# A change to a kernel

A Trainium2 kernel in raw Bass. Each change is traced through the code before it is run; then its result is given, and at the end why.

## The inputs

From the reference program:

~~~python
D_MODEL = 1024
BATCH = 1
SEQ = 512
DEPTH = 1
GDN_HEADS = 4
GDN_HEAD_DIM = 128
GDN_WIDTH = GDN_HEADS * GDN_HEAD_DIM
CONV_WIDTH = 4
CHUNK = 64
SWA_HEADS = 8
SWA_HEAD_DIM = 64
SWA_WIDTH = SWA_HEADS * SWA_HEAD_DIM
DILATED_PATTERNS = ((128, 1), (512, 4), (2048, 16))
NUM_BUCKETS = 32
MAX_DISTANCE = 2048
MIX_WIDTH = GDN_WIDTH + SWA_WIDTH
IN_SIZES = (GDN_WIDTH, GDN_WIDTH, GDN_WIDTH, GDN_WIDTH, GDN_HEADS, GDN_HEADS,
            SWA_WIDTH, SWA_WIDTH, SWA_WIDTH)
IN_COLS = sum(IN_SIZES)
D_FF = ((-(-8 * D_MODEL // 3)) + 255) // 256 * 256
RMS_EPS = 1e-6
DEPTH_2 = 2
GRID_W = 64
CTX_LEN = 256
HEAD_DIM = 64
Q_BLOCK = 128
ROPE_THETA = 10000.0
EPS = 1e-6
MIX_HALF = D_MODEL // 2
NA_HEADS = MIX_HALF // HEAD_DIM
NA_WIN_R = 8
NA_WIN_C = 16
DA_VDIM = 2 * HEAD_DIM
DA_HEADS = MIX_HALF // DA_VDIM
GQA_Q_HEADS = MIX_HALF // HEAD_DIM
GQA_KV_HEADS = GQA_Q_HEADS // 4
HY_WIDTH = MIX_HALF
HY_EMB_DIM = 33
HY_FILTER_ORDER = 64
HY_FAST_DECAY = 0.3
def setup_inputs(seed=0):
    out = dict(first_inputs(seed))
    for name, value in second_inputs(seed + 1).items():
        if name != "x":
            out[name + "_2"] = value
    return out
def setup_inputs(seed=0):
    import zlib
    import numpy as np
    out = dict(_drawn_inputs(seed))
    spreads = {}
    factors = {'ffn_conv_b_2': 7.279,
     'na_q_gain_2': 8.0,
     'na_k_gain_2': 8.0,
     'na_rpb_2': 64.0,
     'da_q_gain_2': 8.0,
     'da_k_gain_2': 8.0,
     'da_lambda_q1_2': 6.789,
     'da_lambda_k1_2': 5.757,
     'da_lambda_q2_2': 8.0,
     'da_lambda_k2_2': 8.0,
     'da_subln_gain_2': 4.798,
     'gqa_q_gain_2': 8.0,
     'gqa_k_gain_2': 8.0,
     'hy_conv_b_2': 4.462,
     'hy_b2_2': 2.732,
     'hy_freq_2': 8.0}
    for name, (base, spread) in spreads.items():
        noise = np.random.default_rng([zlib.crc32(name.encode()), seed]).standard_normal(out[name].shape)
        drawn = base * np.exp(spread * noise) if base else spread * noise
        out[name] = jnp.asarray(drawn.astype(out[name].dtype))
    for name, factor in factors.items():
        out[name] = (out[name] * factor).astype(out[name].dtype)
    return out
~~~

## The kernel

This version passes the check below. Parts that the changes do not touch are left out, as marked.

~~~python
import concourse.bass as bass
import numpy as np
from concourse import mybir
from concourse.alu_op_type import AluOpType as ALU
from contextlib import ExitStack
F32 = mybir.dt.float32
R32 = mybir.dt.float32r
ACT = mybir.ActivationFunctionType
AX = mybir.AxisListType
P = 128
D = 1024
DT = D // P
S = 512
CTX = 256
T = S + CTX
# ... lines 16 to 26 left out
EMB, ORDER = 33, 64
# ... lines 28 to 36 left out
SLOTS = 4
SPLITS = 2
CHUNKS = ((0, 6), (6, 8), (14, 8))
FFN_UNITS = 2 * FT + DT * len(CHUNKS)
LINE = 640
# ... lines 42 to 65 left out
STAGES = [
    "start", "norm1", "dil_project", "dil_attend", "gdn_project", "gdn_masks",
    "gdn_products", "gdn_invert", "gdn_apply", "gdn_scan", "gdn_out", "mix1_split", "mix1_out", "mix1_post", "norm2",
# ... lines 69 to 76 stand in the diff
    ("w_diff_qk", 8), ("w_diff_v", 4), ("w_na_qk", 8), ("w_na_v", 4), ("w_out_e", 8), ("w_ffn2", FFN_UNITS),
    ("w_gqa_qk", 5), ("w_gqa_v", 1), ("w_hy", 12), ("w_out_o", 8), ("w_ffn3", FFN_UNITS),
]
FIRST = {}
UNITS = 0
for _name, _n in STREAM:
    FIRST[_name] = UNITS
# ... lines 84 to 87 left out
        self.eng, self.own, self.n, self.at, self.per = eng, own, 0, None, 0
    def enter(self, at, per):
        self.at, self.per, self.begin = at, per, self.n
# ... lines 91 to 93 left out
        self.at = None
def link(e, ins):
    e.n += 1
    ins.then_inc(e.own, 1)
    e.eng.wait_ge(e.own, e.n if e.at is None else e.at * e.per + (e.n - e.per))
class Core:
    def __init__(self, nc, ctx, dram):
        self.nc, self.ctx, self.dram = nc, ctx, dram
        self.at = nc.sbuf_base + (-nc.sbuf_base) % 32
        self.x = self.place("x_res", DT * T).rearrange("p (t n) -> p t n", t=DT)
        h_at = self.at
        self.h_hi = self.place("act_hi", DT * T, R32).rearrange("p (t n) -> p t n", t=DT)
        self.h_flat = self.over(h_at, "act_place", DT * T)
        mix_at = self.at
        self.mix_flat = self.place("mix", DT * T)
# ... lines 109 to 111 left out
        self.big = self.place("big", 16384)
        self.lo1 = self.over(big_at + 4 * 12288, "act_lo_first", DT * S, R32).rearrange("p (t n) -> p t n", t=DT)
        self.lo2 = self.over(big_at + 4 * 9216, "act_lo_mixer", DT * T, R32).rearrange("p (t n) -> p t n", t=DT)
# ... lines 115 to 117 left out
        self.ring = self.place("ring", SLOTS * D).rearrange("p (s n) -> p s n", s=SLOTS)
        self.w_hi = self.place("w_hi", SPLITS * D, R32).rearrange("p (s n) -> p s n", s=SPLITS)
        self.w_lo = self.place("w_lo", SPLITS * D, R32).rearrange("p (s n) -> p s n", s=SPLITS)
        self.probs = self.place("probs", 2 * T).rearrange("p (s n) -> p s n", s=2)
        self.params = self.place("params", NPARAM)
        self.eps = self.par("eps")
        ada_at = self.at
        self.sq = self.place("sq", 2 * T).rearrange("p (s n) -> p s n", s=2)
        self.rstd = self.place("rstd", T)
        self.probs_t = self.place("probs_t", T)
        levels_at = max(self.at, ada_at + 4 * (5 * D - CCOL["levels"][1]))
# ... lines 129 to 134 stand in the diff
        self.mod = self.mod_flat.rearrange("p (l n s) -> p l n s", l=2, s=2)
        self.small = self.place("small", 128)
        self.ps = ctx.enter_context(nc.psum_tensor("ps", [P, 8 * 512], F32))
        self.sems = {}
        self.slot_landed = [self.sem(f"slot_landed_{i}") for i in range(SLOTS)]
        self.unit_done = self.sem("unit_done")
# ... lines 141 to 151 left out
    def over(self, at, name, cols, dtype=F32):
        return self.nc.alloc_sbuf_tensor_at(name, [P, cols], dtype, offset=at)[:, :]
# ... lines 154 to 157 left out
    def sem(self, name):
        if name not in self.sems:
            self.sems[name] = self.ctx.enter_context(self.nc.semaphore(name))
        return self.sems[name]
    def bank(self, b, n=512, off=0):
        return self.ps[:, b * 512 + off:b * 512 + off + n]
    def view(self, buf, off, *shape):
        n = int(np.prod(shape))
        ap = buf[:, off:off + n]
        if len(shape) == 2:
            ap = ap.rearrange("p (a b) -> p a b", a=shape[0])
        if len(shape) == 3:
            ap = ap.rearrange("p (a b c) -> p a b c", a=shape[0], b=shape[1])
        return ap
    def par(self, name, i=0, n=1):
        return self.params[:, COL[name][0] + i:COL[name][0] + i + n]
    def const(self, name, i=0, n=None):
        return self.consts[:, CCOL[name][0] + i:CCOL[name][0] + i + (n or P)]
    def after(self, eng, stage):
        eng.wait_ge(self.vector_stages, STAGES.index(stage) + 1)
        eng.wait_ge(self.scalar_stages, STAGES.index(stage) + 1)
    def slot_ready(self, eng, u, loop=None):
        more = 0 if loop is None else loop[0] * (16 * loop[1] // SLOTS)
        eng.wait_ge(self.slot_landed[u % SLOTS], more + 16 * (u // SLOTS + 1))
def stage_end(k, eng, sem, stage):
    eng.sem_inc(sem, 1)
# ... lines 184 to 196 left out
def unit_products(k, pe, buf, slot, hi, lo, blocks, widths, ready=None):
    for b in range(blocks):
# ... lines 199 to 201 left out
        col = 0
# ... lines 203 to 207 left out
def dense_tensor(k, pe, name, tiles, hi, lo, widths, evac, ready=None, nbuf=4, behind=None):
    v0 = FIRST[name]
    for j in range(tiles):
        if j >= nbuf:
            pe.wait_ge(evac, j - nbuf + 1)
        pe.wait_ge(k.lo_done, v0 + j + 1)
        unit_products(k, pe, j % nbuf, (v0 + j) % SPLITS, hi, lo, DT, widths, ready if j == 0 else None)
        if behind is not None:
            behind(j)
# ... lines 217 to 241 left out
def norm_square(k, s, name, t, src, n, sq=None):
# ... lines 243 to 251 left out
def norm_gather(k, v, name, t, n, sq=None):
    sq = k.sq if sq is None else sq
# ... lines 254 to 256 left out
def norm_root(k, s, name, n):
    s.eng.wait_ge(k.sem("norm_summed"), summed_before(name) + (1 if name in GATHERED else DT))
    if name in GATHERED:
        ins = s.eng.activation(k.small[:, 96:96 + n // P], k.bank(6, n // P), ACT.Sqrt, bias=k.eps)
    else:
        ins = s.eng.activation(k.rstd[:, 0:n], k.ps[:, 6 * 512:6 * 512 + n], ACT.Sqrt, bias=k.eps)
    ins.then_inc(k.sem("norm_rooted"), 1)
def norm_sum(k, pe, name, t, n, sq=None):
    sq = k.sq if sq is None else sq
# ... lines 266 to 268 left out
    last = pe.matmul(k.bank(6), k.const("ones_d"), sq[:, t % 2, 0:S], start=t == 0, stop=t == DT - 1)
    if n > S:
        last = pe.matmul(k.bank(7, n - S), k.const("ones_d"), sq[:, t % 2, S:n], start=t == 0, stop=t == DT - 1)
    last.then_inc(k.sem("norm_summed"), 1)
def norm_gathered_sum(k, pe, name, n, sq=None):
    sq = k.sq if sq is None else sq
# ... lines 275 to 278 left out
        last = pe.matmul(k.bank(6, 1, b), sq[:, 0, b * P:(b + 1) * P], k.const("ones_d")[:, 0:1], start=True, stop=True)
# ... lines 280 to 282 left out
        last = pe.matmul(k.ps[:, 2048 + b * P:2048 + (b + 1) * P], k.small[:, 104 + b:105 + b].broadcast_to([P, P]),
                         k.const("ident"), start=True, stop=True)
# ... lines 285 to 306 left out
def modulate_vector(k, v, name, lo, n):
    rstd = norm_rstd(k, v, name, n)
# ... lines 309 to 320 left out
def modulate_scalar(k, s, name, layer, shift0, n):
    norm_root(k, s, name, n)
    c0, bufs = DT * LOWERED.index(name), (k.sq[:, 0, 0:n], k.sq[:, 1, 0:n], k.probs[:, 0, 0:n])
    for t in range(DT):
        s.eng.wait_ge(k.sem("norm_scaled"), c0 + t + 1)
        for q, (a, b) in enumerate(((0, S), (S, n))):
            if b > a:
                ins = s.eng.activation(bufs[t % 3][:, a:b], bufs[t % 3][:, a:b], ACT.Identity,
# ... lines 329 to 333 left out
        self.k, self.name, self.tiles, self.values, self.units = k, name, tiles, values, units
# ... lines 335 to 440 left out
                    link(v, v.eng.tensor_tensor(k.probs_t[:, 0:S], k.bank(bank), k.const("sin", 0, S), ALU.mult))
                    link(v, v.eng.tensor_tensor(x[:, 0:S], x[:, 0:S], k.const("cos", 0, S), ALU.mult))
# ... lines 443 to 448 left out
    def __init__(self, k, pairs, third, before=None):
# ... lines 450 to 474 left out
        self.last = dict(pairs=self.nth(N), parted=self.first["parted"] + self.wide[N], mixed=self.first["mixed"] + joined,
                         scaled=self.first["scaled"] + 2 * N - joined, chunks=count["chunks"], act=count["act"], dve=count["dve"])
# ... lines 477 to 485 left out
        at = 2 * T * (p % 2)
        return self.k.pair_turned[:, at + a * P:at + b * P]
    def small(self, p, first, h):
        at = first + 2 * (p % 2) + h
# ... lines 490 to 554 left out
        def copy(p, first, end):
            for by, use, a, b, turned, _ in self.chunks[p][first:end]:
                if by == "act":
                    s.eng.wait_ge(self.turned, turned)
                    s.eng.copy(self.probs_turned(p, a, b), k.bank(self.turn_bank(use), (b - a) * P)).then_inc(self.copied[by], 1)
# ... lines 560 to 635 left out
    rstd = norm_rstd(k, v, name, S)
# ... lines 637 to 666 left out
    rstd = norm_rstd(k, v, name, S)
# ... lines 668 to 691 left out
        self.u0, self.ada, self.norm = FIRST[name], ada, norm
# ... lines 693 to 704 left out
        k, at = self.k, ADA * self.ada + n
# ... lines 706 to 720 left out
        k, at = self.k, ADA * self.ada + n
# ... lines 722 to 768 left out
def ffn_scalar(f, s):
    k, n = f.k, f.n
    for c, (m0, nm) in enumerate(CHUNKS):
# ... lines 772 to 776 left out
        def up(it, static):
            for a in range(2):
                m = it * 2 + (m0 + a)
                g = 2048 * a
                tmp = k.probs[:, a, 0:n]
# ... lines 782 to 809 left out
def ffn_vector(f, v):
    k, n = f.k, f.n
    for c, (m0, nm) in enumerate(CHUNKS):
        u = f.u0 + f.off(c)
        def up(it):
            for a in range(2):
                m = it * 2 + (m0 + a)
                g, val = 2048 * a, 2048 * a + 1024
                tmp = k.probs[:, a, :]
                if f.layer is not None:
                    v.eng.wait_ge(f.lin, m + 1)
                    for q, (lo, hi) in enumerate(f.parts):
# ... lines 822 to 824 left out
                        ins = v.eng.scalar_tensor_tensor(tmp[:, lo:hi - 1], k.ps[:, g + lo + 1:g + hi],
# ... lines 826 to 850 left out
        for j in range(DT):
            buf = 1024 * (j % 3)
            v.eng.wait_ge(k.unit_done, u + 2 * nm + j + 1)
            if f.layer is None:
                if c == 0:
                    ins = v.eng.tensor_copy(f.total[:, j, :], k.bank(2 * (j % 3)))
                else:
                    ins = v.eng.tensor_tensor(f.total[:, j, :], k.bank(2 * (j % 3)), f.total[:, j, :], ALU.add)
            else:
                for q, (a, b) in enumerate(f.parts):
                    ins = v.eng.scalar_tensor_tensor(k.x[:, j, a:b], k.ps[:, buf + a:buf + b],
# ... lines 862 to 968 left out
def gqa_project(k):
    q, key, val = gqa_views(k)
    return Projection(k, "w_gqa_qk", 5, "w_gqa_v", 1, P, val, 28, 8, turned=0, jobs=
                      [(q[:, t, 0:S], k.const("heads64"), k.par("gqa_q"), "eps_query", float(HD), True) for t in range(4)]
                      + [(key[:, 0, :], k.const("heads64"), k.par("gqa_k"), "eps", 1.0, True)])
# ... lines 974 to 995 stand in the diff
    return k.small[:, col:col + 16].rearrange("p (b h) -> p h b", h=GH)
def chunk_mat(k, n, blocks):
# ... lines 998 to 1015 left out
def start_scalar(k, s):
    s.eng.wait_ge(k.loaded, 32)
    s.eng.wait_ge(k.sem("lam_sums"), 1)
    s.eng.activation(k.small[:, 114:116], k.bank(7, 2), ACT.Exp).then_inc(k.sem("lam_exps"), 1)
    s.eng.wait_ge(k.sem("lam_exps"), 1)
def values_vector(k, v, name, units, dst, width, blocks):
    v.eng.wait_ge(k.unit_done, FIRST[name] + units)
    for b in range(blocks):
        link(v, v.eng.tensor_copy(dst[:, b, :], k.bank(b, width)))
def dil_project_tensor(k, pe):
    dense_tensor(k, pe, "w_dil_qk", 8, k.h_hi, k.lo1, (S,), k.sem("dil_project_evac"), (k.sem("norm_lo"), 0))
# ... lines 1027 to 1031 left out
        last = pe.matmul(k.ps[0:8, b * 512:b * 512 + n], k.consts[0:1, CCOL["ones"][0]:CCOL["ones"][0] + 8],
                         logs[:, off:off + n], start=False, stop=True)
# ... lines 1034 to 1042 left out
def dil_project_scalar(k, s):
    q, key, _, _ = dil_views(k)
    evac = k.sem("dil_project_evac")
    for j in range(8):
        s.eng.wait_ge(k.unit_done, FIRST["w_dil_qk"] + j + 1)
        split_ahead(k, s, FIRST["w_dil_qk"] + j + 1 + SPLITS)
        src = k.bank(2 * (j % 4))
# ... lines 1050 to 1058 left out
def gdn_project_tensor(k, pe):
# ... lines 1060 to 1063 left out
        last = products(pe, k.ps[0:GATES, 512:2 * 512], (k.w_hi[:, slot, w], k.w_lo[:, slot, w]),
                        (k.h_hi[:, b, 0:S], k.lo1[:, b, 0:S]), b == 0, b == DT - 1)
    last.then_inc(k.unit_done, 1)
    def behind(j):
# ... lines 1068 to 1075 left out
def gdn_project_scalar(k, s):
# ... lines 1077 to 1092 left out
    for j in range(16):
# ... lines 1094 to 1096 left out
        src = k.bank(2 * (j % 4))
# ... lines 1098 to 1107 left out
def gdn_project_vector(k, v):
    x = gdn_views(k)["qkvg"]
    v.eng.wait_ge(k.unit_done, FIRST["w_gdn_gates"] + 1)
    for j in range(12):
        gdn_gates_vector(k, v, j)
        v.eng.wait_ge(k.sem("gdn_lin"), j + 1)
        for back in (1, 2, 3):
            ins = v.eng.scalar_tensor_tensor(x[:, j, back:S], k.bank(2 * (j % 4), S - back), k.par("conv_w", 4 * j + 3 - back),
# ... lines 1116 to 1136 left out
        link(s, s.eng.activation(soft, soft, ACT.Exp, scale=-1.0))
        s.eng.activation(soft, soft, ACT.Ln, bias=k.par("one")[DECAYS]).then_inc(k.sem("gates_exp"), 1)
# ... lines 1139 to 1169 left out
        for row, at, bank in ((y, DECAYS, 1), (beta, slice(0, GH), 3)):
# ... lines 1171 to 1181 left out
        for bank, tile, left in ((0, 8 + h, "masks_v_left"), (1, 4 + h, "masks_k_left")):
# ... lines 1183 to 1207 left out
        link(v, v.eng.tensor_tensor(m["at"][:, blk, :], m["at"][:, blk, :], chunk_mat(k, UPTO, 4), ALU.mult))
# ... lines 1209 to 1227 left out
        for dst, src in ((m["a"][:, blk, :], small_bank(k, base)), (m["at"][:, blk, :], small_bank(k, base + 1)),
                         (m["egc"][:, h, :], k.bank(base + 2))):
# ... lines 1230 to 1373 left out
def gdn_scan_vector(k, v):
    m = gdn_views(k)
    for n in range(S // CHUNK):
        r = slice(CHUNK * (n % 2), CHUNK * (n % 2) + CHUNK)
        for h in range(GH):
            v.eng.wait_ge(k.sem("scan_read"), GH * n + h + 1)
            v.eng.tensor_tensor(m["v_new"][r, h, :], m["u"][r, 4 * h + n // 2, :], k.ps[r, (4 + h) * 512:(4 + h) * 512 + P],
                                ALU.subtract).then_inc(k.sem("scan_new"), 1)
        for h in range(GH):
            v.eng.wait_ge(k.sem("scan_added"), GH * n + h + 1)
            v.eng.scalar_tensor_tensor(m["state"][:, h, :], m["state"][:, h, :],
                                       m["egc"][:, h, CHUNK * n + CHUNK - 1:CHUNK * (n + 1)], k.bank(4 + h, P, P),
                                       ALU.mult, ALU.add).then_inc(k.sem("scan_state"), 1)
    v.eng.wait_ge(k.sem("scan_state"), GH * (S // CHUNK))
def gdn_out_scalar(k, s):
    s.eng.wait_ge(k.sem("scan_made"), 1)
    for h in range(GH):
        if h >= 2:
            s.eng.wait_ge(k.sem("gdn_out_sums"), h - 1)
        s.eng.activation(k.sq[:, h % 2, 0:S], k.bank(h), ACT.Square).then_inc(k.sem("gdn_out_squares"), 1)
    s.eng.wait_ge(k.sem("gdn_out_sums"), GH)
    s.eng.activation(k.small[:, 16:32], k.bank(4, 16), ACT.Sqrt, bias=k.eps).then_inc(k.sem("gdn_out_roots"), 1)
# ... lines 1396 to 1411 left out
def gdn_out_vector(k, v):
# ... lines 1413 to 1416 left out
    v.eng.reciprocal(k.small[:, 32:48], k.small[:, 16:32]).then_inc(k.sem("gdn_out_inverted"), 1)
# ... lines 1418 to 1423 left out
def mix1_out_vector(k, v):
    m = k.view(k.big, 0, DT, S)
    for j in range(DT):
        v.eng.wait_ge(k.unit_done, FIRST["w_out1"] + j + 1)
        v.eng.tensor_copy(m[:, j, :], k.bank(2 * (j % 3))).then_inc(k.sem("mix1_evac"), 1)
        v.eng.wait_ge(k.sem("mix1_evac"), j + 1)
        if j >= 2:
            norm_gather(k, v, "mix1_post", j - 1, S)
    norm_gather(k, v, "mix1_post", DT - 1, S)
# ... lines 1433 to 1468 stand in the diff
def hy_net_vector(k, v, n):
    r = slice(0, ORDER)
    arg, turns = k.probs[r, 1, 0:S], k.sq[r, 0, 0:S]
    v.eng.wait_ge(k.sem("hy_layer"), n + 1)
    link(v, v.eng.tensor_scalar(arg, k.ps[r, 512:512 + S], k.par("hy_b", n)[r], k.par("hy_freq")[r], ALU.add, ALU.mult))
    link(v, v.eng.tensor_scalar(turns, arg, 1.0 / (2.0 * np.pi), ROUND, ALU.mult, ALU.add))
    link(v, v.eng.tensor_scalar(turns, turns, ROUND, None, ALU.subtract))
# ... lines 1476 to 1585 stand in the diff
    d = k.dram
    for half, landed in enumerate(k.x_loaded):
        tiles = slice(half * DT // 2, (half + 1) * DT // 2)
        sp.dma_start(k.x[:, tiles, 0:S], d["x"][:, tiles, :]).then_inc(landed, 16)
    sp.dma_start(k.params[:, :], d["params"]).then_inc(k.loaded, 16)
    early, late = CCOL["levels"][1], CCOL["na_mask"][0]
    sp.dma_start(k.consts[:, early:late], d["consts"][:, early:late]).then_inc(k.loaded, 16)
    for name, n in STREAM:
        u0 = FIRST[name]
        def load(a, it=0):
# ... lines 1596 to 1602 stand in the diff
                    load(a, it)
        for a in range(looped * SLOTS, n):
            if name == "w_out_e" and a == SLOTS + SPLITS:
                k.after(sp, "na_project")
                for t in (1, 2, 3):
                    load_na_bias(k, sp, t)
# ... lines 1609 to 1614 stand in the diff
                    .then_inc(k.sem("dil_bias"), 16)
            load(a)
            if u0 + a == SLOTS - 1:
                for dst, src in ((k.consts[:, 0:early], d["consts"][:, 0:early]),
                                 (k.consts[:, late:NCONST], d["consts"][:, late:NCONST]), (k.x[:, :, S:T], d["ctx"])):
                    sp.dma_start(dst, src).then_inc(k.loaded_late, 16)
    k.after(sp, "ffn3")
    sp.dma_start(d["out"], k.x[:, :, 0:S]).then_inc(k.sem("out_written"), 16)
    sp.wait_ge(k.sem("out_written"), 16)
def gpsimd_program(k, pool):
    def lower(a, it=0):
        pool.wait_ge(k.hi_done, it * SLOTS + (a + 1))
        pool.tensor_tensor(k.w_lo[:, a % SPLITS, :], k.ring[:, a % SLOTS, :], k.w_hi[:, a % SPLITS, :].bitcast(F32),
                           ALU.subtract).then_inc(k.lo_done, 1)
# ... lines 1629 to 1637 left out
    done = 0
    for stage, values, units in (("dil", "w_dil_v", 4), ("diff", "w_diff_v", 4), ("na", "w_na_v", 4),
                                 ("gqa", "w_gqa_v", 1)):
        lower_units(done, FIRST[values] + units + SPLITS)
        done = FIRST[values] + units + SPLITS
        k.pairs[stage].gpsimd(pool)
    lower_units(done, UNITS)
def load_distance_tables(k, act):
    hot, d = k.sem("dil_tables"), k.dram
    act.dma_start(k.big[0:BUCKETS, 10240:10240 + LINE], d["buckets"]).then_inc(hot, 16)
    act.dma_start(k.big[0:BUCKETS, 10880:10888], d["rel_bias"]).then_inc(hot, 16)
    act.dma_start(k.big[0:1, 10888:10888 + LINE], d["log_counts"]).then_inc(hot, 16)
def load_na_bias(k, sp, t):
    wide = 2 * GRID_W - 1
    for h in (2 * t, 2 * t + 1):
        for a in range(2):
# ... lines 1654 to 1668 stand in the diff
    norm_gathered_sum(k, pe, "norm1", S)
    dil_project_tensor(k, pe)
    k.after(pe, "dil_project")
# ... lines 1672 to 1689 left out
    dense_tensor(k, pe, "w_out1", DT, k.h_hi, k.mix_lo, (S,), k.sem("mix1_evac"), mix_lower("mix1"), nbuf=3)
# ... lines 1691 to 1703 left out
    dense_tensor(k, pe, "w_out_e", DT, k.h_hi, k.mix_lo, (S, CTX), k.sem("mix_e_evac"), mix_lower("mix_e"), nbuf=3)
    norm_gathered_sum(k, pe, "mod_f0", T)
    ffn_tensor(Ffn(k, "w_ffn2", 0, T, 1, "mod_a1"), pe, norm_lo("mod_f0"))
    gqa_project(k).tensor(pe, k.lo2, norm_lo("mod_a1"))
# ... lines 1708 to 1721 stand in the diff
    norm_gathered_sum(k, pe, "mod_f1", S)
    ffn_tensor(Ffn(k, "w_ffn3", 1, S, None, None), pe, norm_lo("mod_f1"))
def scalar_program(k, act):
    s = Serial(act, k.sem("scalar_own"))
    end = lambda stage: stage_end(k, act, k.scalar_stages, stage)
# ... lines 1727 to 1786 left out
    ffn_scalar(Ffn(k, "w_ffn2", 0, T, 1, "mod_a1"), s)
    end("ffn2")
    modulate_scalar(k, s, "mod_a1", 1, 0, T)
# ... lines 1790 to 1808 stand in the diff
    along_scalar(k, s, "w_out_o", k.sem("mix_o_evac"), "mod_f1", k.x, S)
    end("mix_o_out")
# ... lines 1811 to 1814 left out
def vector_program(k, dve):
    v = Serial(dve, k.sem("vector_own"))
    end = lambda stage: stage_end(k, dve, k.vector_stages, stage)
# ... lines 1818 to 1820 left out
    for landed in k.x_loaded:
        dve.wait_ge(landed, 16)
# ... lines 1823 to 1880 left out
    end("gqa_project")
    k.pairs["gqa"].vector(v)
# ... lines 1883 to 1893 stand in the diff
    end("mix_o_split")
    residual_vector(k, v, "w_out_o", 1, S, k.sem("mix_o_evac"), "mod_f1")
# ... lines 1896 to 1949 left out
    return np.concatenate([out[name] for name, _ in CONSTS], axis=1)
# ... lines 1951 to 1960 left out
def hyena_tables():
# ... lines 1962 to 1964 left out
    w = f(2.0 * np.pi) * np.arange(S, dtype=f)[:, None] / f(S)
    freq = np.linspace(1e-4, bands - 1, bands, dtype=f)[None, :]
# ... lines 1967 to 1977 stand in the diff
    return np.ascontiguousarray(a.reshape(nt * (kt // blocks), P, blocks * P))
def by_input(w):
# ... lines 1980 to 1984 left out
    return np.stack([a, b], axis=1).reshape(2 * len(a), P, D)
# ... lines 1986 to 2065 left out
def kernel(**inputs):
# ... lines 2067 to 2069 left out
    arrays, dram = {}, {}
# ... lines 2071 to 2073 left out
        dram[name] = handle if name in ("rpb", "cond_rows") else handle.ap()
    dram["lines"] = nc.dram_tensor("bias_lines", (8, LINE), F32)
    dram["out"] = nc.dram_tensor("out_0", (P, DT, S), F32, kind="ExternalOutput").ap()
# ... lines 2077 to 2080 left out
~~~

## The check

Each version is built for the chip and then run in the instruction-level simulator with its race detector on. The run must end, and the outputs must be finite and agree with the reference within bounds. A version can fail by a data race, a semaphore race, a deadlock, NaN or inf, wrong values, a read of memory that it has not written, or a refusal by the build. The simulator fills memory that was never written with NaN and refuses most reads of bytes that still belong to an earlier tile.

## Change 1, to the kernel above

~~~diff
--- before.py
+++ after.py
@@ -69,8 +69,7 @@
     "ffn1", "ffn1_post",
     "mod_a0", "diff_project", "diff_attend", "na_project", "na_attend",
     "mix_e_split", "mix_e_out", "mod_f0", "ffn2",
-    "mod_a1", "gqa_project", "gqa_attend", "hy_project", "hy_turn", "hy_taps", "hy_forward",
-    "hy_inverse", "mix_o_split", "mix_o_out", "mod_f1", "ffn3", "end",
+    "mod_a1", "gqa_project", "gqa_attend", "hy_project", "hy_inverse", "mix_o_split", "mix_o_out", "mod_f1", "ffn3", "end",
 ]
 STREAM = [
     ("w_dil_qk", 8), ("w_dil_v", 4), ("w_gdn_gates", 1), ("w_gdn", 16), ("w_out1", 8), ("w_ffn1", FFN_UNITS),
@@ -129,6 +128,7 @@
         self.at = levels_at + (-levels_at) % 32
         self.ada = self.over(ada_at, "ada_place", 5 * D).rearrange("p (s n) -> p s n", s=5)
         self.pair_probs = [self.probs.rearrange("p s n -> p (s n)"), self.over(ada_at, "pair_probs", 2 * T)]
+        self.hy_odd = self.over(ada_at + 4 * 4 * T, "hy_odd", 4 * S)
         self.pair_turned = self.over(ada_at + 4 * 2 * T, "pair_turned", 4 * T)
         self.consts = self.place("consts", NCONST)
         self.mod_flat = self.place("mod", 2 * 96)
@@ -974,22 +974,30 @@
 def hy_views(k):
     b = {}
     b["x"] = k.view(k.big, 0, 12, S)
-    b["z"] = k.view(k.big, 6144, 4, S)
-    b["even"] = k.view(k.big, 8192, 4, S)
-    b["odd"] = k.view(k.big, 10240, 4, S)
-    b["yc"] = k.view(k.big, 12288, 4, S)
-    b["ys"] = k.view(k.big, 14336, 4, S)
-    b["w4"] = k.big[0:ORDER, 12288:12288 + D]
     b["w1"] = k.big[0:EMB, 6144:6144 + ORDER]
     b["w2"] = k.big[0:ORDER, 6208:6208 + ORDER]
     b["w3"] = k.big[0:ORDER, 6272:6272 + ORDER]
     b["feats"] = k.big[0:EMB, 6400:6400 + S]
-    b["cos"] = k.view(k.h_flat, 0, 4, S)
-    b["sin"] = k.view(k.h_flat, 2048, 4, S)
-    b["decay"] = k.view(k.h_flat, 4096, 4, S)
-    b["inverse_cos"] = b["decay"]
-    b["inverse_sin"] = b["sin"]
+    b["even"] = k.view(k.big, 6912, 4, S)
+    b["odd"] = k.hy_odd.rearrange("p (t n) -> p t n", t=4)
+    b["w4"] = k.big[0:ORDER, 15360:15360 + D]
+    b["decay"] = k.view(k.mix_flat, 4 * T, 4, S)
+    b["tables"] = k.x[:, :, S:T]
+    b["kc"] = k.view(k.big, 9216, 2, 2, S)
+    b["ks"] = k.view(k.big, 11264, 2, 2, S)
+    b["inverse"] = k.view(k.big, 13312, 2, 4, CTX)
+    b["z"] = k.view(k.h_flat, 0, 4, S)
+    b["zc"] = k.view(k.h_flat, 2048, 2, S)
+    b["zs"] = k.view(k.h_flat, 3072, 2, S)
+    b["yc"] = k.view(k.big, 6144, 2, S)
+    b["ys"] = k.view(k.big, 7168, 2, S)
+    b["part"] = k.view(k.big, 15360, 2, S)
+    b["uw"] = (k.view(k.h_flat, 4096, 4, S), k.view(k.h_flat, 0, 4, S))
     return b
+def odd_banks(n):
+    return 2 * n + 1
+def even_banks(n):
+    return 2 * n
 def spread(ap, n):
     return ap.unsqueeze(2).broadcast_to([ap.shape[0], ap.shape[1], n])
 def by_head(k, col):
@@ -1433,36 +1441,50 @@
 def hy_project_scalar(k, s):
     x = hy_views(k)["x"]
     for j in range(12):
+        if j in (2, 4, 6):
+            hy_net_scalar(k, s, j // 2 - 1)
         s.eng.wait_ge(k.unit_done, FIRST["w_hy"] + j + 1)
         split_ahead(k, s, FIRST["w_hy"] + j + 1 + SPLITS)
-        if j in (3, 6, 9):
-            hy_net_scalar(k, s, j // 3 - 1)
         s.eng.activation(x[:, j, :], k.bank(2 * (j % 4)), ACT.Identity, bias=k.par("hy_conv_b", j),
                          scale=k.par("hy_conv_w", 3 * j + 1)).then_inc(k.sem("hy_lin"), 1)
         s.eng.wait_ge(k.sem("hy_lin"), j + 1)
 def hy_project_vector(k, v):
     x = hy_views(k)["x"]
     for j in range(12):
-        if j in (2, 5, 8):
-            hy_net_vector(k, v, j // 3)
+        if j in (1, 3, 5):
+            hy_net_vector(k, v, j // 2)
+        if 7 <= j < 11:
+            hy_taps_vector(k, v, j - 7)
         v.eng.wait_ge(k.sem("hy_lin"), j + 1)
         link(v, v.eng.scalar_tensor_tensor(x[:, j, 1:S], k.bank(2 * (j % 4), S - 1), k.par("hy_conv_w", 3 * j),
                                           x[:, j, 1:S], ALU.mult, ALU.add))
         v.eng.scalar_tensor_tensor(x[:, j, 0:S - 1], k.bank(2 * (j % 4), S - 1, 1), k.par("hy_conv_w", 3 * j + 2),
                                    x[:, j, 0:S - 1], ALU.mult, ALU.add).then_inc(k.sem("hy_taps_done"), 1)
         v.eng.wait_ge(k.sem("hy_taps_done"), j + 1)
-    for t in range(4):
-        link(v, v.eng.tensor_tensor(x[:, 8 + t, :], x[:, 8 + t, :], x[:, 4 + t, :], ALU.mult))
-def hy_net_tensor(k, pe, j):
+        if j >= 8:
+            v.eng.tensor_tensor(x[:, j, :], x[:, j, :], x[:, j - 4, :], ALU.mult).then_inc(k.sem("hy_z_made"), 1)
+            v.eng.wait_ge(k.sem("hy_z_made"), j - 7)
+def hy_project_tensor(k, pe, j):
     b = hy_views(k)
-    if j == 1:
+    if j == 0:
         pe.wait_ge(k.sem("hy_net_loaded"), 64)
         pe.matmul(k.ps[0:ORDER, 512:512 + S], b["w1"], b["feats"], start=True, stop=True).then_inc(k.sem("hy_layer"), 1)
     for n, w in ((1, "w2"), (2, "w3")):
-        if j == 3 * n + 1:
+        if j == 2 * n:
             pe.wait_ge(k.sem("hy_sin"), n)
             pe.matmul(k.ps[0:ORDER, 512:512 + S], b[w], k.probs[0:ORDER, 0, 0:S], start=True, stop=True)\
                 .then_inc(k.sem("hy_layer"), 1)
+    if 6 <= j < 10:
+        t = j - 6
+        if t == 0:
+            pe.wait_ge(k.sem("hy_sin"), 3)
+            pe.wait_ge(k.sem("hy_tables"), 32)
+        if t >= 2:
+            pe.wait_ge(k.sem("hy_taps_made"), t - 1)
+        hid = k.probs[0:ORDER, 0, 0:S].rearrange("p (n two) -> p two n", two=2)[:, t // 2, (t % 2) * P:(t % 2 + 1) * P]
+        for half, bank in enumerate((3, 5) if t % 2 == 0 else (7, 1)):
+            last = pe.matmul(k.bank(bank), hid, b["w4"][:, half * S:(half + 1) * S], start=True, stop=True)
+        last.then_inc(k.sem("hy_raw"), 1)
 def hy_net_scalar(k, s, n):
     s.eng.wait_ge(k.sem("hy_reduced"), n + 1)
     s.eng.activation(k.probs[0:ORDER, 0, 0:S], k.probs[0:ORDER, 1, 0:S], ACT.Sin).then_inc(k.sem("hy_sin"), 1)
@@ -1476,110 +1498,132 @@
     link(v, v.eng.scalar_tensor_tensor(arg, turns, -TWO_PI_HI, arg, ALU.mult, ALU.add))
     link(v, v.eng.scalar_tensor_tensor(arg, turns, -TWO_PI_LO, arg, ALU.mult, ALU.add))
     v.eng.tensor_scalar(arg, arg, PI_IN, -PI_IN, ALU.min, ALU.max).then_inc(k.sem("hy_reduced"), 1)
-def hy_turn_tensor(k, pe):
+def hy_taps_vector(k, v, t):
     b = hy_views(k)
-    for t in range(4):
-        if t >= 2:
-            pe.wait_ge(k.sem("hy_z_kept"), t - 1)
-        for c in range(4):
-            last = pe.transpose(k.bank(6 + t % 2, P, c * P), b["x"][:, 8 + c, t * P:(t + 1) * P], k.const("ident"))
-        last.then_inc(k.sem("hy_z_turned"), 1)
-def hy_turn_scalar(k, s):
-    b = hy_views(k)
-    for t in range(4):
-        s.eng.wait_ge(k.sem("hy_z_turned"), t + 1)
-        s.eng.copy(b["z"][:, t, :], k.bank(6 + t % 2)).then_inc(k.sem("hy_z_kept"), 1)
-    s.eng.wait_ge(k.sem("hy_z_kept"), 4)
-def hy_taps_tensor(k, pe):
-    b = hy_views(k)
-    pe.wait_ge(k.sem("hy_tables"), 32)
-    def sums(t):
-        pe.wait_ge(k.sem("hy_sizes"), t + 1)
-        for c in range(4):
-            last = pe.matmul(k.bank(4 + c, 1), k.sq[:, t % 2, c * P:(c + 1) * P], k.const("ones")[:, 0:1],
-                             start=t == 0, stop=t == 3)
-        last.then_inc(k.sem("hy_summed"), 1)
-    for t in range(4):
-        if t >= 2:
-            pe.wait_ge(k.sem("hy_taps_made"), t - 1)
-        hid = k.probs[0:ORDER, 0, t * P:(t + 1) * P]
-        pe.matmul(k.bank(2 * (t % 2)), hid, b["w4"][:, 0:S], start=True, stop=True)
-        pe.matmul(k.bank(2 * (t % 2) + 1), hid, b["w4"][:, S:2 * S], start=True, stop=True).then_inc(k.sem("hy_raw"), 1)
-        if t >= 1:
-            sums(t - 1)
-    sums(3)
-def hy_taps_vector(k, v):
-    b = hy_views(k)
-    v.eng.wait_ge(k.sem("hy_tables"), 32)
-    fwd, bwd = k.rstd[:, 0:S], k.probs_t[:, 0:S]
-    for t in range(4):
-        v.eng.wait_ge(k.sem("hy_raw"), t + 1)
-        link(v, v.eng.tensor_tensor(fwd, k.bank(2 * (t % 2)), b["decay"][:, t, :], ALU.mult))
-        if t == 0:
-            link(v, v.eng.scalar_tensor_tensor(bwd, k.bank(1), k.par("hy_first"), b["decay"][:, 0, :], ALU.mult, ALU.mult))
-        else:
-            link(v, v.eng.tensor_tensor(bwd, k.bank(2 * (t % 2) + 1), b["decay"][:, t, :], ALU.mult))
-        link(v, v.eng.tensor_tensor(b["even"][:, t, :], fwd, bwd, ALU.add))
-        link(v, v.eng.tensor_tensor(b["odd"][:, t, :], fwd, bwd, ALU.subtract))
-        v.eng.scalar_tensor_tensor(fwd, fwd, -1.0, fwd, ALU.mult, ALU.max).then_inc(k.sem("hy_taps_made"), 1)
-        v.eng.wait_ge(k.sem("hy_taps_made"), t + 1)
-        link(v, v.eng.scalar_tensor_tensor(bwd, bwd, -1.0, bwd, ALU.mult, ALU.max))
-        if t >= 2:
-            v.eng.wait_ge(k.sem("hy_summed"), t - 1)
-        v.eng.tensor_tensor(k.sq[:, t % 2, 0:S], fwd, bwd, ALU.add).then_inc(k.sem("hy_sizes"), 1)
-        v.eng.wait_ge(k.sem("hy_sizes"), t + 1)
-    v.eng.wait_ge(k.sem("hy_summed"), 4)
-    for c in range(4):
-        link(v, v.eng.reciprocal(k.small[:, 124 + c:125 + c], k.bank(4 + c, 1)))
-def hy_forward_tensor(k, pe):
-    b = hy_views(k)
-    pe.wait_ge(k.sem("hy_transforms"), 32)
-    for f in range(4):
-        if f >= 2:
-            pe.wait_ge(k.sem("hy_product"), f - 1)
-        col = slice(f * P, (f + 1) * P)
-        for n, (table, src) in enumerate((("cos", "z"), ("sin", "z"), ("cos", "even"), ("sin", "odd"))):
-            for t in range(4):
-                last = pe.matmul(k.bank(4 * (f % 2) + n), b[table][:, t, col], b[src][:, t, :], start=t == 0, stop=t == 3)
-        last.then_inc(k.sem("hy_bins"), 1)
-def hy_forward_scalar(k, s):
-    for f in range(4):
-        s.eng.wait_ge(k.sem("hy_bins"), f + 1)
-        if f >= 1:
-            s.eng.wait_ge(k.sem("hy_product"), f)
-        link(s, s.eng.copy(k.sq[:, 0, 0:S], k.bank(4 * (f % 2))))
-        s.eng.copy(k.sq[:, 1, 0:S], k.bank(4 * (f % 2) + 1)).then_inc(k.sem("hy_bins_kept"), 1)
-        s.eng.wait_ge(k.sem("hy_bins_kept"), f + 1)
-def hy_forward_vector(k, v):
-    b = hy_views(k)
-    zc, zs, tmp = k.sq[:, 0, 0:S], k.sq[:, 1, 0:S], k.rstd[:, 0:S]
-    for f in range(4):
-        kc, ks = k.bank(4 * (f % 2) + 2), k.bank(4 * (f % 2) + 3)
-        yc, ys = b["yc"][:, f, :], b["ys"][:, f, :]
-        v.eng.wait_ge(k.sem("hy_bins_kept"), f + 1)
-        link(v, v.eng.tensor_tensor(yc, zc, kc, ALU.mult))
-        link(v, v.eng.tensor_tensor(tmp, zs, ks, ALU.mult))
-        link(v, v.eng.tensor_tensor(yc, yc, tmp, ALU.subtract))
-        link(v, v.eng.tensor_tensor(ys, zc, ks, ALU.mult))
-        link(v, v.eng.tensor_tensor(tmp, zs, kc, ALU.mult))
-        v.eng.tensor_tensor(ys, ys, tmp, ALU.add).then_inc(k.sem("hy_product"), 1)
-        v.eng.wait_ge(k.sem("hy_product"), f + 1)
+    fwd, bwd, sizes = k.rstd[:, 0:S], k.probs_t[:, 0:S], k.sq[:, 1, 0:S]
+    raw = (3, 5) if t % 2 == 0 else (7, 1)
+    v.eng.wait_ge(k.sem("hy_raw"), t + 1)
+    link(v, v.eng.tensor_tensor(fwd, k.bank(raw[0]), b["decay"][:, t, :], ALU.mult))
+    if t == 0:
+        ins = v.eng.scalar_tensor_tensor(bwd, k.bank(raw[1]), k.par("hy_first"), b["decay"][:, t, :], ALU.mult, ALU.mult)
+    else:
+        ins = v.eng.tensor_tensor(bwd, k.bank(raw[1]), b["decay"][:, t, :], ALU.mult)
+    ins.then_inc(k.sem("hy_taps_made"), 1)
+    v.eng.wait_ge(k.sem("hy_taps_made"), t + 1)
+    v.eng.tensor_tensor(b["even"][:, t, :], fwd, bwd, ALU.add)
+    link(v, v.eng.tensor_tensor(b["odd"][:, t, :], fwd, bwd, ALU.subtract))
+    link(v, v.eng.scalar_tensor_tensor(fwd, fwd, -1.0, fwd, ALU.mult, ALU.max))
+    link(v, v.eng.scalar_tensor_tensor(bwd, bwd, -1.0, bwd, ALU.mult, ALU.max))
+    if t == 0:
+        link(v, v.eng.tensor_tensor(sizes, fwd, bwd, ALU.add))
+    else:
+        link(v, v.eng.tensor_tensor(sizes, sizes, fwd, ALU.add))
+        link(v, v.eng.tensor_tensor(sizes, sizes, bwd, ALU.add))
+    if t == 3:
+        v.eng.sem_inc(k.sem("hy_sizes"), 1)
+def hy_transform_tensor(k, pe, f, cos_src, sin_src, bank):
+    tables, col = hy_views(k)["tables"], slice(f * P, (f + 1) * P)
+    for n in range(4):
+        src = cos_src if n < 2 else sin_src
+        for tile in range(2):
+            last = pe.matmul(k.bank(bank(n)), tables[:, 2 * n + tile, col], src[:, 2 * (n % 2) + tile, :],
+                             start=tile == 0, stop=tile == 1)
+    return last
 def hy_inverse_tensor(k, pe):
     b = hy_views(k)
-    for n, (src, table) in enumerate((("yc", "inverse_cos"), ("ys", "inverse_sin"))):
-        pe.wait_ge(k.sem("hy_" + table), 16)
+    pe.wait_ge(k.sem("hy_transforms"), 16)
+    pe.wait_ge(k.sem("hy_sizes"), 1)
+    pe.wait_ge(k.sem("hy_taps_done"), 9)
+    for c in range(4):
+        last = pe.matmul(k.bank(0, 1, c), k.sq[:, 1, c * P:(c + 1) * P], k.const("ones")[:, 0:1], start=True, stop=True)
+    last.then_inc(k.sem("hy_summed"), 1)
+    hy_transform_tensor(k, pe, 0, b["even"], b["odd"], odd_banks).then_inc(k.sem("hy_kernel_bins"), 1)
+    pe.wait_ge(k.sem("hy_taps_done"), 12)
+    pe.wait_ge(k.sem("hy_sized"), 1)
+    hy_transform_tensor(k, pe, 1, b["even"], b["odd"], even_banks).then_inc(k.sem("hy_kernel_bins"), 1)
+    pe.wait_ge(k.sem("hy_kernel_kept"), 1)
+    for c in range(4):
+        pe.wait_ge(k.sem("hy_z_made"), c + 1)
+        z = b["x"][:, 8 + c, :].rearrange("p (n two) -> p two n", two=2)
+        for t in range(4):
+            last = pe.transpose(k.bank(odd_banks(c), P, t * P), z[:, t // 2, (t % 2) * P:(t % 2 + 1) * P], k.const("ident"))
+        last.then_inc(k.sem("hy_z_turned"), 1)
+    pe.wait_ge(k.sem("hy_kernel_kept"), 2)
+    pe.wait_ge(k.sem("hy_z_kept"), 4)
+    hy_transform_tensor(k, pe, 0, b["z"], b["z"], even_banks).then_inc(k.sem("hy_bins"), 1)
+    hy_transform_tensor(k, pe, 1, b["z"], b["z"], odd_banks).then_inc(k.sem("hy_bins"), 1)
+    pe.wait_ge(k.sem("hy_inverse_loaded"), 16)
+    for f in range(2):
+        pe.wait_ge(k.sem("hy_product"), f + 1)
         for c in range(4):
-            for f in range(4):
-                last = pe.matmul(k.bank(c), b[src][:, f, c * P:(c + 1) * P], b[table][:, f, :],
-                                 start=n == 0 and f == 0, stop=n == 1 and f == 3, skip_group_check=True)
-            if n == 1:
+            for e in range(2):
+                for n in range(2):
+                    last = pe.matmul(k.bank(even_banks(c), CTX, e * CTX), b["uw"][f][:, 2 * n + e, c * P:(c + 1) * P],
+                                     b["inverse"][:, f, 2 * n + e, :], start=f == 0 and n == 0, stop=f == 1 and n == 1,
+                                     skip_group_check=True)
+            if f == 1:
                 last.then_inc(k.sem("hy_back"), 1)
+def hy_inverse_scalar(k, s):
+    b = hy_views(k)
+    for f, bank in enumerate((odd_banks, even_banks)):
+        s.eng.wait_ge(k.sem("hy_kernel_bins"), f + 1)
+        if f:
+            s.eng.wait_ge(k.sem("hy_kernel_kept"), f)
+        else:
+            s.eng.wait_ge(k.sem("hy_summed"), 1)
+        link(s, s.eng.copy(k.sq[:, 0, 0:S], k.bank(bank(0))))
+        s.eng.copy(k.sq[:, 1, 0:S], k.bank(bank(2))).then_inc(k.sem("hy_kernel_left"), 1)
+    for c in range(4):
+        s.eng.wait_ge(k.sem("hy_z_turned"), c + 1)
+        s.eng.copy(b["z"][:, :, c * P:(c + 1) * P], k.bank(odd_banks(c)).rearrange("p (t n) -> p t n", t=4))\
+            .then_inc(k.sem("hy_z_kept"), 1)
+    for f, bank in enumerate((even_banks, odd_banks)):
+        s.eng.wait_ge(k.sem("hy_bins"), f + 1)
+        if f:
+            s.eng.wait_ge(k.sem("hy_spectrum"), f)
+        else:
+            s.eng.wait_ge(k.sem("hy_kernel_kept"), 2)
+        link(s, s.eng.copy(k.sq[:, 0, 0:S], k.bank(bank(0))))
+        s.eng.copy(k.sq[:, 1, 0:S], k.bank(bank(2))).then_inc(k.sem("hy_bins_left"), 1)
+    s.eng.wait_ge(k.sem("hy_bins_left"), 2)
+def hy_mirror_vector(k, v, c, si, bank, done):
+    v.eng.tensor_tensor(c[:, 0, :], k.sq[:, 0, 0:S], k.bank(bank(1)), ALU.add)
+    v.eng.tensor_tensor(c[:, 1, :], k.sq[:, 0, 0:S], k.bank(bank(1)), ALU.subtract)
+    v.eng.tensor_tensor(si[:, 0, :], k.sq[:, 1, 0:S], k.bank(bank(3)), ALU.add)
+    v.eng.tensor_tensor(si[:, 1, :], k.bank(bank(3)), k.sq[:, 1, 0:S], ALU.subtract).then_inc(done, 1)
 def hy_inverse_vector(k, v):
-    x = hy_views(k)["x"]
+    b = hy_views(k)
+    x = b["x"]
+    v.eng.wait_ge(k.sem("hy_summed"), 1)
+    v.eng.reciprocal(k.small[:, 124:128], k.bank(0, 4)).then_inc(k.sem("hy_sized"), 1)
+    v.eng.wait_ge(k.sem("hy_sized"), 1)
+    for f, bank in enumerate((odd_banks, even_banks)):
+        v.eng.wait_ge(k.sem("hy_kernel_left"), f + 1)
+        hy_mirror_vector(k, v, b["kc"][:, f], b["ks"][:, f], bank, k.sem("hy_kernel_kept"))
+        v.eng.wait_ge(k.sem("hy_kernel_kept"), f + 1)
+    zc, zs, yc, ys, part = b["zc"], b["zs"], b["yc"], b["ys"], b["part"]
+    for f, bank in enumerate((even_banks, odd_banks)):
+        kc, ks, uw = b["kc"][:, f], b["ks"][:, f], b["uw"][f]
+        v.eng.wait_ge(k.sem("hy_bins_left"), f + 1)
+        hy_mirror_vector(k, v, zc, zs, bank, k.sem("hy_spectrum"))
+        v.eng.wait_ge(k.sem("hy_spectrum"), f + 1)
+        v.eng.tensor_tensor(yc, zc, kc, ALU.mult)
+        link(v, v.eng.tensor_tensor(part, zs, ks, ALU.mult))
+        link(v, v.eng.tensor_tensor(yc, yc, part, ALU.subtract))
+        v.eng.tensor_tensor(ys, zc, ks, ALU.mult)
+        link(v, v.eng.tensor_tensor(part, zs, kc, ALU.mult))
+        link(v, v.eng.tensor_tensor(ys, ys, part, ALU.add))
+        v.eng.tensor_tensor(uw[:, 0, :], yc[:, 0, :], yc[:, 1, :], ALU.add)
+        v.eng.tensor_tensor(uw[:, 1, :], yc[:, 0, :], yc[:, 1, :], ALU.subtract)
+        v.eng.tensor_tensor(uw[:, 2, :], ys[:, 0, :], ys[:, 1, :], ALU.subtract)
+        v.eng.tensor_tensor(uw[:, 3, :], ys[:, 0, :], ys[:, 1, :], ALU.add).then_inc(k.sem("hy_product"), 1)
+        v.eng.wait_ge(k.sem("hy_product"), f + 1)
     for c in range(4):
         out = k.mix[:, 4 + c, 0:S]
         v.eng.wait_ge(k.sem("hy_back"), c + 1)
-        link(v, v.eng.tensor_scalar(out, k.bank(c), k.small[:, 124 + c:125 + c], None, ALU.mult))
+        link(v, v.eng.tensor_scalar(out.rearrange("p (n two) -> p two n", two=2),
+                                    k.bank(even_banks(c)).rearrange("p (two n) -> p two n", two=2),
+                                    k.small[:, 124 + c:125 + c], None, ALU.mult))
         link(v, v.eng.scalar_tensor_tensor(out, x[:, 8 + c, :], k.par("hy_skip", c), out, ALU.mult, ALU.add))
         link(v, v.eng.tensor_tensor(out, out, x[:, c, :], ALU.mult))
 def sync_program(k, sp):
@@ -1596,7 +1640,7 @@
             if u0 + a >= SLOTS:
                 sp.wait_ge(k.lo_done, it * SLOTS + (u0 + a - SLOTS + 1))
             sp.dma_start(k.ring[:, (u0 + a) % SLOTS, :], d[name][it * SLOTS + a]).then_inc(k.slot_landed[(u0 + a) % SLOTS], 16)
-        looped = n // SLOTS if u0 >= SLOTS and n >= 3 * SLOTS else 0
+        looped = n // SLOTS if u0 >= SLOTS and n > 3 * SLOTS else 0
         if looped:
             with sp.Fori(0, looped) as it:
                 for a in range(SLOTS):
@@ -1609,6 +1653,12 @@
             if name == "w_na_qk" and a == SLOTS + SPLITS:
                 k.after(sp, "diff_attend")
                 load_na_bias(k, sp, 0)
+            if name == "w_hy" and a == SLOTS + SPLITS:
+                k.after(sp, "gqa_project")
+                load_hyena(k, sp)
+            if name == "w_out_o" and a == SPLITS:
+                sp.wait_ge(k.unit_done, FIRST["w_hy"] + 12)
+                sp.dma_start(hy_views(k)["inverse"], d["idft"]).then_inc(k.sem("hy_inverse_loaded"), 16)
             if name == "w_gdn_gates":
                 sp.wait_ge(k.sem("dil_lines_out"), 16)
                 sp.dma_start(dil_views(k)[3], bass.AP(k.dram["lines"], 0, [[1, P], [LINE, 8], [1, S]]))\
@@ -1654,15 +1704,12 @@
             sp.dma_start(na_bias(k)[h][GRID_W * a:GRID_W * (a + 1), :, :],
                          bass.AP(k.dram["rpb"], (h * 15 + a) * wide, [[1, GRID_W], [wide, 14], [1, GRID_W]]))\
                 .then_inc(k.sem(f"na_bias_{t}"), 16)
-def load_hyena_net(k, act):
+def load_hyena(k, sp):
     b, d = hy_views(k), k.dram
-    for name, src in (("w1", "hy_w1"), ("w2", "hy_w2"), ("w3", "hy_w3"), ("feats", "feats")):
-        act.dma_start(b[name], d[src]).then_inc(k.sem("hy_net_loaded"), 16)
-def load_hyena_tables(k, act):
-    b, d = hy_views(k), k.dram
-    for name, src, landed in (("w4", "hy_w4", "hy_tables"), ("decay", "decay", "hy_tables"),
-                              ("cos", "dft_cos", "hy_transforms"), ("sin", "dft_sin", "hy_transforms")):
-        act.dma_start(b[name], d[src]).then_inc(k.sem(landed), 16)
+    for name, src, landed in (("w1", "hy_w1", "hy_net_loaded"), ("w2", "hy_w2", "hy_net_loaded"), ("w3", "hy_w3", "hy_net_loaded"),
+                              ("feats", "feats", "hy_net_loaded"), ("w4", "hy_w4", "hy_tables"), ("decay", "decay", "hy_tables"),
+                              ("tables", "dft", "hy_transforms")):
+        sp.dma_start(b[name], d[src]).then_inc(k.sem(landed), 16)
 def tensor_program(k, pe):
     start_tensor(k, pe)
     k.after(pe, "start")
@@ -1708,14 +1755,7 @@
     k.after(pe, "gqa_project")
     k.pairs["gqa"].tensor(pe)
     k.after(pe, "gqa_attend")
-    dense_tensor(k, pe, "w_hy", 12, k.h_hi, k.lo2, (S,), k.sem("hy_taps_done"), behind=lambda j: hy_net_tensor(k, pe, j))
-    k.after(pe, "hy_project")
-    hy_turn_tensor(k, pe)
-    k.after(pe, "hy_turn")
-    hy_taps_tensor(k, pe)
-    k.after(pe, "hy_taps")
-    hy_forward_tensor(k, pe)
-    k.after(pe, "hy_forward")
+    dense_tensor(k, pe, "w_hy", 12, k.h_hi, k.lo2, (S,), k.sem("hy_taps_done"), behind=lambda j: hy_project_tensor(k, pe, j))
     hy_inverse_tensor(k, pe)
     k.after(pe, "hy_inverse")
     dense_tensor(k, pe, "w_out_o", DT, k.h_hi, k.mix_lo, (S,), k.sem("mix_o_evac"), mix_lower("mix_o"), nbuf=3)
@@ -1790,19 +1830,11 @@
     end("mod_a1")
     gqa_project(k).scalar(s)
     end("gqa_project")
-    load_hyena_net(k, act)
     k.pairs["gqa"].scalar(s)
     end("gqa_attend")
     hy_project_scalar(k, s)
     end("hy_project")
-    load_hyena_tables(k, act)
-    hy_turn_scalar(k, s)
-    end("hy_turn")
-    end("hy_taps")
-    act.dma_start(hy_views(k)["inverse_cos"], k.dram["idft_cos"]).then_inc(k.sem("hy_inverse_cos"), 16)
-    hy_forward_scalar(k, s)
-    end("hy_forward")
-    act.dma_start(hy_views(k)["inverse_sin"], k.dram["idft_sin"]).then_inc(k.sem("hy_inverse_sin"), 16)
+    hy_inverse_scalar(k, s)
     end("hy_inverse")
     mix_split_scalar(k, s, "mix_o", S)
     end("mix_o_split")
@@ -1883,11 +1915,6 @@
     end("gqa_attend")
     hy_project_vector(k, v)
     end("hy_project")
-    end("hy_turn")
-    hy_taps_vector(k, v)
-    end("hy_taps")
-    hy_forward_vector(k, v)
-    end("hy_forward")
     hy_inverse_vector(k, v)
     end("hy_inverse")
     mix_split_vector(k, v, "mix_o", S)
@@ -1967,11 +1994,14 @@
     feats = np.concatenate([t, np.cos(freq * w), -np.sin(freq * w)], axis=1).T
     deltas = np.linspace(np.log(1e-2) / 1.5, np.log(1e-2) / 0.3, HALF, dtype=f)
     decay = np.exp(-t * np.abs(deltas))
-    angle = np.pi / (2 * S) * ((2 * np.arange(S)[None, :] + 1) * np.arange(S)[:, None] % (4 * S))
-    tiles = lambda a: np.ascontiguousarray(a.reshape(4, P, -1).transpose(1, 0, 2).astype(f))
-    return {"feats": np.ascontiguousarray(feats.astype(f)), "decay": tiles(decay),
-            "dft_cos": tiles(np.cos(angle)), "dft_sin": tiles(np.sin(angle)),
-            "idft_cos": tiles(np.cos(angle).T / S), "idft_sin": tiles(np.sin(angle).T / S)}
+    token = (2 * (P * np.arange(2)[None, :, None] + np.arange(P)[None, None, :]) + np.arange(2)[:, None, None]).reshape(4, P)
+    half = np.arange(CTX)
+    angle = np.pi / (2 * S) * ((2 * half[None, None, :] + 1) * token[:, :, None] % (4 * S))
+    forward = np.concatenate([np.cos(angle), np.sin(angle)])
+    back = np.stack([np.cos(angle), np.sin(angle)]).reshape(4, CTX, 2, P) / S
+    return {"feats": np.ascontiguousarray(feats.astype(f)), "decay": np.ascontiguousarray(decay[token].transpose(1, 0, 2).astype(f)),
+            "dft": np.ascontiguousarray(forward.transpose(1, 0, 2).astype(f)),
+            "idft": np.ascontiguousarray(back.transpose(3, 2, 0, 1).astype(f))}
 def by_output(w, blocks=DT):
     kt, nt = w.shape[0] // P, w.shape[1] // P
     a = w.reshape(kt // blocks, blocks, P, nt, P).transpose(3, 0, 2, 1, 4)
~~~

### Trace

1. Hunks in order.
   - STAGES drops hy_turn, hy_taps and hy_forward.
   - `hy_odd` (4*S floats) is laid at ada_at + 16T bytes.
   - `hy_views` moves buffers into big, h_flat, mix_flat and k.x[:, :, S:T].
   - The network layers move to j=0/2/4 on tensor, 1/3/5 on vector and 2/4/6 on scalar, and taps come inside the w_hy projection.
   - The inverse stage now holds size sums, half-length kernel transforms, turns, spectra, products and the inverse, on even and odd banks.
   - Sync loop test becomes `n > 3 * SLOTS`; sync issues the hyena loads and `inverse`.
   - Programs lose the removed stages. Host tables become `dft` and `idft`, with a token order.

2. Stages: are waits on removed names left? The diff removes the three `k.after` calls and the matching `end` calls on both engines. Both engines still end hy_project and hy_inverse, so the index counts agree.

3. Space of `hy_odd`: sq is 6144 bytes, rstd 3072, probs_t 3072, so it starts at 12288 past ada_at and ends at 20480, exactly the end of `ada`. `consts` may begin at ada_at + 20480 - 4*CCOL["levels"][1], so its first columns may share these bytes. The CONSTS order and the later readers of those columns are in left-out lines, so this stays unseen.

4. Sync stream: w_hy has n=12, so `n > 12` is false and a=0..11 run unrolled. At a=6 sync waits for gqa_project. Before it, a=5 needs lo_done for w_hy unit 1, and gpsimd lowers FIRST["w_gqa_v"]+1+2, that is w_hy units 0 and 1, before its pair work. No cycle. For w_out_o, a=2 waits unit_done of all w_hy units. The scalar engine splits at most w_out_o units 0 and 1 during w_hy, and both are loaded already. No cycle there either.

5. Load targets: net inputs at big 6144..6912, w4 at 15360..16384, decay at mix 3072..5120, tables in the context columns of x. lo2 is big 9216..15360, untouched. The context residual is last needed by mod_a1, before gqa_project ends; the later residual and output use S. Whether `gqa_views` reaches 15360 is left out. `inverse` at 13312..15360 lies on lo2, and its DMA waits for unit_done + 12, so those reads are complete.

6. Network order: tensor j=0 gives hy_layer 1; vector j=1 gives hy_reduced 1; scalar j=2 gives hy_sin 1; tensor j=2 waits on it. Next, tensor j=2, vector 3, scalar 4, tensor 4, then vector 5, scalar 6, tensor 6. Vector j=5 needs only hy_lin 5 beforehand, and tensor j=6 needs hy_taps_done 3. The chain advances.

7. Taps: t=0 at tensor j=6 uses banks 3 and 5, t=1 uses 7 and 1, t=2 waits hy_taps_made 1, t=3 waits 2. The increment sits on the second PSUM reader and the first is linked. Bank 1's network result was read before hy_sin 3. Dense output uses banks 0, 2, 4, 6 only. `even` at 6912..8960 misses w1..feats and kc at 9216. `even` has no increment of its own, but vector FIFO order and the linked following operations lead to `hy_sizes`.

8. Token order: `token` index 2e+a equals 2*(128a+p)+e; hid takes parity t//2 and half t%2. These agree, decay follows the same array, and token 0 is row 0 of t=0, where `hy_first` is used.

9. Kernel transform: the size sums use bank 0 after hy_taps_done 9; each column is a lone start/stop product, so cleared bits harm nothing. f=0 goes to banks 1, 3, 5, 7 after hy_sizes. f=1 goes to 0, 2, 4, 6 after hy_taps_done 12 and hy_sized. Scalar copies bank(0) and bank(2) of the set, and vector reads the others after hy_kernel_left. Scalar's next overwrite of sq waits hy_kernel_kept 1.

10. Turns: odd banks are reused after hy_kernel_kept 1, with x channels gated by hy_z_made c+1. z fills h_flat 0..2048 only after the tensor engine has left w_hy. Bins f=0 take even banks after hy_kernel_kept 2; bins f=1 take odd banks after hy_z_kept 4. uw[1] overlays z, written after hy_bins_left 2, hence after z is read. yc and ys overlay `even`, already consumed; part overlays w4, also consumed.

11. Mirror arithmetic: bin 511-h has angle πt - a, so cosine becomes even minus odd and sine becomes odd minus even. `hy_mirror_vector` does that. For the inverse, even tokens need yc0+yc1 and ys0-ys1, and odd tokens yc0-yc1 and ys0+ys1. uw slots 0, 2 and 1, 3 match index 2n+e, and `idft` has axes p, f, 2n+e, token. The formulas hold.

12. Inverse accumulation: do the flags preserve partial sums? The output is `k.bank(even_banks(c), CTX, e * CTX)`, so e=0 has columns 0..255 and e=1 columns 256..511 of the same 2 KiB bank and the same quadrants. The flag is `start=f == 0 and n == 0`. For c=0, bank 0:
    - f=0, e=0, n=0: start, bits cleared then set on 0..255; n=1 adds.
    - f=0, e=1, n=0: start again. The Trainium skill's PSUM page says first_mm clears the written bits of the whole bank over the quadrants written, keeping data. Columns 0..255 now have clear bits.
    - f=0, e=1, n=1: adds on 256..511.
    - f=1, e=0, n=0: no start, bits clear on 0..255, so it overwrites. The f=0 contribution is lost. n=1 then adds to the new value.
    - f=1, e=1: bits are set, so the sums are complete.

13. Does anything rescue this? The f=0 and f=1 passes are separated by the wait on hy_product 2, and all four channel tiles (banks 0, 2, 4, 6) follow the same sequence. `skip_group_check=True` removes a complaint, not the clearing. The old loop had one group per bank with a single start, so it did not meet this.

14. Consequence: every even token of the Hyena convolution holds only bins from f=1 (128..255 and mirrors 256..383). The values are finite, scaled by `small`, then added to the skip term, gated, and passed to w_out_o. The hy_freq and bias factors in the inputs do not remove the convolution term.

15. Last evacuation: vector reads the bank as (two n) and writes the strided output as (n two), 512 elements each, after hy_back c+1. Shapes agree, and decay, which shares this part of mix, was last read by vector itself.

16. Weighing: unseen parts are the early constants under `hy_odd` and gqa's use of big above 15360. The waits traced show no cycle or race. The certain fault on every schedule is the second start in each shared bank, which drops half of the spectrum for even tokens. The forecast is finite but wrong output.

Verdict before the run: it gives wrong values (chance of passing: 8 in 100).

### Result

The version passed the check.

## Why change 1 passed

A near version read memory that it had not written, or went out of bounds:

~~~text
RuntimeError: Attempt to read data for sbuf tensor hy_odd_11339 (id: 45) accessed memory that's potentially conflicting with
  - hy_odd_20228 (line 152, 
~~~

From that version to this one:

~~~diff
--- before.py
+++ after.py
@@ -121,5 +121,5 @@
         self.params = self.place("params", NPARAM)
         self.eps = self.par("eps")
-        ada_at = self.ada_at = self.at
+        ada_at = self.at
         self.sq = self.place("sq", 2 * T).rearrange("p (s n) -> p s n", s=2)
         self.rstd = self.place("rstd", T)
@@ -129,4 +129,5 @@
         self.ada = self.over(ada_at, "ada_place", 5 * D).rearrange("p (s n) -> p s n", s=5)
         self.pair_probs = [self.probs.rearrange("p s n -> p (s n)"), self.over(ada_at, "pair_probs", 2 * T)]
+        self.hy_odd = self.over(ada_at + 4 * 4 * T, "hy_odd", 4 * S)
         self.pair_turned = self.over(ada_at + 4 * 2 * T, "pair_turned", 4 * T)
         self.consts = self.place("consts", NCONST)
@@ -979,5 +980,5 @@
     b["feats"] = k.big[0:EMB, 6400:6400 + S]
     b["even"] = k.view(k.big, 6912, 4, S)
-    b["odd"] = k.over(k.ada_at + 4 * 4 * T, "hy_odd", 4 * S).rearrange("p (t n) -> p t n", t=4)
+    b["odd"] = k.hy_odd.rearrange("p (t n) -> p t n", t=4)
     b["w4"] = k.big[0:ORDER, 15360:15360 + D]
     b["decay"] = k.view(k.mix_flat, 4 * T, 4, S)
~~~

The easiest place to break was the handle for the `odd` taps. `hy_taps_vector` writes `b["odd"]` and `hy_inverse_tensor` reads it, each through its own `hy_views(k)` call. The near version called `k.over(k.ada_at + 4 * 4 * T, "hy_odd", 4 * S)` inside `hy_views`, so every call made another tensor on the same bytes. The message names two of them, `hy_odd_11339` and `hy_odd_20228`: the read went through one while the bytes conflicted with another. Which call made which is only likely. The rule comes from the message and the stated check, which refuses most reads of bytes that still belong to an earlier tile. Here `self.hy_odd = self.over(...)` runs once in `Core`, and `hy_views` only rearranges it.

The passing run does not explain the accumulation flags. `start=f == 0 and n == 0` fires at e=0 and again at e=1 in one bank. By the skill's PSUM page the second start clears the bank's bits, so f=1, e=0, n=0 would overwrite. The pass disagrees: likely the bounds admit the loss. That is not shown, and the chip result is not run.

The trace in hindsight. Steps 12 to 14 decided the forecast. Their loop count is right: two starts per shared bank, in columns 0..255 and 256..511. The unchecked step was from the PSUM page's chip rule to "The forecast is finite but wrong output": neither the simulator's clearing granularity nor the size of the lost term against the bounds was established. The printed code shows neither, though the chip concern stands and this passing version carries it.

Step 3 added up `hy_odd` correctly, 12288 to 20480 bytes, but never asked how many handles name those bytes. `b["odd"] = k.hy_odd.rearrange(...)` beside the single `self.hy_odd = self.over(...)` would have closed that before the run. Step 3 also omitted the overlap with `pair_turned`, 6144 to 18432 bytes; `k.after(pe, "gqa_attend")` ahead of w_hy, and `hy_raw` before the vector writes, order it.

To carry over. When a view helper called by several engine programs gains an overlaid buffer, check that the allocation happens once and that writer and reader share that handle. When two column groups share a PSUM bank, count the starts and treat the chip's bank-wide clear and the simulator's verdict as separate questions.
